# A change to a kernel

A Trainium2 kernel in raw Bass. Each change is traced through the code before it is run; then its result is given, and at the end why.

## The inputs

From the reference program:

~~~python
D_MODEL = 1024
BATCH = 1
SEQ = 512
DEPTH = 1
S5_GROUPS = 16
S5_GROUP_DIM = 16
S5_WIDTH = S5_GROUPS * S5_GROUP_DIM
S5_STATE = 64
S5_DT_MIN = 1e-3
S5_DT_MAX = 1e-1
MLSTM_HEADS = 4
MLSTM_HEAD_DIM = 96
MLSTM_WIDTH = MLSTM_HEADS * MLSTM_HEAD_DIM
MLSTM_CHUNK = 128
CONV_WIDTH = 4
FOX_HEADS = 6
FOX_HEAD_DIM = 64
FOX_WIDTH = FOX_HEADS * FOX_HEAD_DIM
FOX_BLOCK = 128
N_BRANCHES = 3
FFN_HIDDEN = -(-8 * D_MODEL // (3 * 256)) * 256
EPS = 1e-6
IN_SIZES = (S5_WIDTH,
            MLSTM_WIDTH,
            MLSTM_WIDTH,
            MLSTM_WIDTH,
            MLSTM_HEADS,
            MLSTM_HEADS,
            FOX_WIDTH,
            FOX_WIDTH,
            FOX_WIDTH,
            FOX_HEADS,
            N_BRANCHES * D_MODEL)
N_IN = S5_WIDTH + 3 * MLSTM_WIDTH + 2 * MLSTM_HEADS + 3 * FOX_WIDTH + FOX_HEADS + N_BRANCHES * D_MODEL
kernel_name = 'hybrid_s5_mlstm_fox_adaln'
~~~

The reference program's inputs, by name, type and shape:

~~~text
x: float32 [1, 512, 1024]
c: float32 [1, 1024]
mod_w: float32 [1, 1024, 6144]
mod_b: float32 [1, 6144]
norm1_g: float32 [1, 1024]
norm2_g: float32 [1, 1024]
w_in: float32 [1, 1024, 5646]
b_in: float32 [1, 5646]
s5_a_re: float32 [1, 16, 64]
s5_a_im: float32 [1, 16, 64]
s5_log_dt: float32 [1, 16]
s5_b_re: float32 [1, 16, 64, 16]
s5_b_im: float32 [1, 16, 64, 16]
s5_c_re: float32 [1, 16, 16, 64]
s5_c_im: float32 [1, 16, 16, 64]
s5_d: float32 [1, 256]
s5_w_glu: float32 [1, 256, 256]
mlstm_conv_w: float32 [1, 4, 384]
mlstm_conv_b: float32 [1, 384]
mlstm_wq: float32 [1, 4, 96, 96]
mlstm_wk: float32 [1, 4, 96, 96]
mlstm_norm_g: float32 [1, 384]
w_up_s5: float32 [1, 256, 1024]
w_up_mlstm: float32 [1, 384, 1024]
w_up_fox: float32 [1, 384, 1024]
w_out: float32 [1, 1024, 1024]
ffn_w1: float32 [1, 1024, 2816]
ffn_w3: float32 [1, 1024, 2816]
ffn_w2: float32 [1, 2816, 1024]
final_g: float32 [1024]
~~~

## The kernel

This version passes the check below. Parts that the changes do not touch are left out, as marked.

~~~python
import math
from contextlib import ExitStack
import concourse.bass as bass
from concourse import mybir
F32 = mybir.dt.float32
F32R = mybir.dt.float32r
I32 = mybir.dt.int32
ALU = mybir.AluOpType
ACT = mybir.ActivationFunctionType
AX = mybir.AxisListType
P = 128
D = 1024
KB = D // P
L = 512
NT = L // P
FF = 2816
NF = FF // P
EPS = 1e-6
S5W, GD, NST = 256, 16, 64
NS5 = S5W // GD * NST // P
MH, MD = 4, 96
MW = MH * MD
FH, FD = 6, 64
FW = FH * FD
NEG = -1.0e30
MAGIC = 1.5 * 2.0 ** 23
TWO_PI = 2.0 * math.pi
# ... lines 28 to 30 left out
TURN = 6.2831850
OFF_MQK = S5W
OFF_MI = S5W + 3 * MW
OFF_MF = OFF_MI + MH
OFF_FQ = OFF_MF + MH
OFF_FF = OFF_FQ + 3 * FW
OFF_G = OFF_FF + FH
NIN = OFF_G + 3 * D
A_CHUNKS = ([("u", i) for i in range(2)] + [("mqk", i) for i in range(3)] + [("f", 0)]
# ... lines 40 to 42 left out
NA = len(A_CHUNKS)
# ... lines 44 to 46 left out
VB = {"u": 0, "mqk": 2, "mv": 5, "mo": 8, "fq": 11, "fk": 14, "fv": 17, "g": 20}
S_F = A_CHUNKS.index(("f", 0))
S_UP = NA
S_OUT = S_UP + KB
# ... lines 51 to 53 left out
HEAD_PARTS = [(0, 0, 0, 96, 0), (1, 0, 96, 128, 0), (1, 1, 0, 64, 32),
              (2, 1, 64, 128, 0), (2, 2, 0, 32, 64), (3, 2, 32, 128, 0)]
PJ = [0, 512, 896, 1152]
def bcast(ap, n):
    return ap.unsqueeze(2).broadcast_to([ap.shape[0], ap.shape[1], n])
def build(nc, x, c, mod_w, mod_b, norm1_g, norm2_g, w_in, b_in, a_re, a_im, log_dt, b_re, b_im,
# ... lines 60 to 62 left out
    with es:
        base = (nc.sbuf_base + 127) // 128 * 128
        KiB = 1024
        def at(name, shape, dt, kib):
            return nc.alloc_sbuf_tensor_at(name, shape, dt, offset=base + int(kib * KiB))
        def sem(name):
            return es.enter_context(nc.semaphore(name))
        small = [0.0]
        def sm(name, cols, dt=F32, parts=P):
            t = at(name, [parts] + list(cols), dt, small[0])
            size = 4
            for n in cols:
                size *= n
            small[0] += (size + 31) // 32 * 32 / KiB
            return t
# ... lines 78 to 142 left out
        X = 131
# ... lines 144 to 156 left out
        Z = X + 29.5
# ... lines 158 to 194 left out
        XT = Z + 12.125
# ... lines 196 to 219 left out
        ps = [es.enter_context(nc.psum_tensor(f"bank{i}", [P, 512], F32)) for i in range(8)]
# ... lines 221 to 238 left out
        t_rows = sem("rows_transposed")
        t_cols = sem("columns_copied")
# ... lines 241 to 359 left out
        def w_high(s):
            return whi_3[:] if s == 3 else whi[:, s % 3]
        block = es.enter_context(nc.Block())
        def win_cols(kind, i):
            c0 = COL0[kind] + P * i
            return w_in[:, c0:c0 + P].rearrange("(k p) n -> p k n", p=P)
        def row_view(v, r):
            return v.rearrange("(r n) -> r n", n=P) if r > 1 else v.rearrange("(r n) -> r n", r=1)
# ... lines 368 to 374 left out
        SLOT_LOADS = {}
# ... lines 376 to 384 left out
        DVE_COLS = 1280
        PE_COLS = ((1280, 1792), (1792, 2048))
        C_AT, B_AT = 4, 5
        ANG_AT = {1: (0,), 2: (1, 2, 3), 5: (4, 5, 6, 7)}
        VIN_AT = (8, 10)
        KM_AT = (9, 12)
        Y5_AT = (14, 17)
        MQK_AT = [18 + 3 * h for h in range(MH)]
        FOX_AT = 31
        LATE = (2, 4, 3, 5)
        SLAB_T = 24
        LATE_AT = (26, 29, 32, 41)
        LATE_BANK = (2, 2, 6, 7)
        H2_POOL = (2, 5)
        BT_BANK = (2, 3, 4, 7)
        VIN_BANK = ((3, 4), (2, 7))
        Y5_BANK = (3, 4)
        FBANK = (0, 1, 2, 3, 7, 4, 5, 0)
# ... lines 403 to 503 left out
        def _(pool):
# ... lines 505 to 516 left out
            T = nc.gpsimd.tensor_tensor
            nc.gpsimd.memset(hkr[:], 0.0).then_inc(s_const, 1)
            nc.gpsimd.memset(sst[:, :, :, 0:1], 0.0).then_inc(s_const, 1)
            def link(ins):
                steps[0] += 1
                ins.then_inc(pool_step, 1)
                pool.wait_ge(pool_step, steps[0])
            def c_(n):
                return sp[:, n]
            def tt(o, a, b, op):
                link(T(o, a, b, op))
            def ts(o, a, s1, s2, op0, op1=None):
                link(nc.gpsimd.tensor_scalar(o, a, s1, s2, op0, op1) if op1 is not None
                     else nc.gpsimd.tensor_scalar(o, a, s1, None, op0))
            def stt(o, a, s1, b, op0, op1):
                ts(c_(PT), a, s1, None, op0)
                tt(o, c_(PT), b, op1)
# ... lines 534 to 585 left out
        def _(act):
            steps = [0]
            def link(ins):
                steps[0] += 1
                ins.then_inc(act_step, 1)
                act.wait_ge(act_step, steps[0])
            A = nc.scalar.activation
# ... lines 593 to 612 left out
            def tables():
                act.wait_ge(s_ang, NS5)
                A(tab_s[:], tab_c[:], ACT.Sin, scale=TURN).then_inc(s_tab, 1)
                link(A(tab_c[:], tab_c[:], ACT.Abs))
                A(tab_c[:], tab_c[:], ACT.Sin, bias=halfpi[:, 0:1], scale=-TURN).then_inc(s_tab, 1)
            def hi(s):
                act.wait_ge(w_loaded[s % 4], SLOT_LOADS[s])
                if s >= 4:
                    act.wait_ge(w_mm, s - 2)
                if s == S_F:
                    A(w_high(s)[:, :, 0:10], raw[:, s % 4, :, 0:10], ACT.Copy)
                    A(w_high(s)[:, :, 32:36], raw[:, s % 4, :, 32:36], ACT.Copy).then_inc(w_hi, 1)
                else:
                    A(w_high(s), raw[:, s % 4], ACT.Copy).then_inc(w_hi, 1)
# ... lines 627 to 675 left out
            def fox_copy(n):
                t, h = divmod(n, FH)
                act.wait_ge(s_ft, n + 1)
                if n >= 2:
                    act.wait_ge(s_fv, n - 1)
                A(pt[:, n % 2, 0:P * (t + 1)], ps[5][:, 0:P * (t + 1)], ACT.Copy).then_inc(s_fc, 1)
            def fox_exp(n):
                t, h = divmod(n, FH)
                act.wait_ge(s_fm, n + 1)
                if n >= 3:
                    act.wait_ge(s_ft, n - 2)
                if n == 0:
                    act.wait_ge(s_mcol, 3)
                ln = P * (t + 1)
                A(pf[:, n % 3, 0:ln], ps[3 + n % 2][:, 0:ln], ACT.Exp, bias=nmx[:, n % 2:n % 2 + 1],
                  accum_out=rsum[:, n:n + 1]).then_inc(s_fe, 1)
            def fox_hi(t):
                act.wait_ge(s_foc, t + 1)
                A(yf_hi[:, :, t * P:(t + 1) * P], fox[:, :, t * P:(t + 1) * P], ACT.Copy).then_inc(s_yhi, 1)
            def row_copy(n):
                act.wait_ge(s_mrow, n + 1)
                ln = PE_COLS[n][1] - PE_COLS[n][0]
                A(modrow[:, n, 0:ln], ps[4 + n][0:1, 0:ln], ACT.Copy).then_inc(s_mrowc, 1)
# ... lines 699 to 715 left out
            def scaled(n):
                if n == 0:
                    act.wait_ge(s_gs2, 1)
                    act.wait_ge(s_x2t, KB)
                    act.wait_ge(s_up, 3 * KB)
                A(z_hi[:, n], xT[:, n], ACT.Copy, scale=gs2[:, n:n + 1]).then_inc(s_zhi, 1)
                A(x1g[:, n], xT[:, n], ACT.Copy, scale=gs2[:, n:n + 1]).then_inc(s_x1g, 1)
# ... lines 723 to 831 left out
            def hi4(s, need):
                act.wait_ge(w_loaded[s % 4], SLOT_LOADS[s])
                act.wait_ge(w_mm, need)
                A(whi4[:, s % 4], raw[:, s % 4], ACT.Copy).then_inc(w_hi, 1)
# ... lines 836 to 872 left out
            def silu_pair(i, u):
                n = i * 2 + u
                act.wait_ge(w_mm, n * 2 + (S_F1 + 1))
                A(sil[:, u], ps[2 * u][:], ACT.Silu).then_inc(s_sil, 1)
                act.wait_ge(s_act, n + 3)
                A(a_hi[:, bass.ds(n, 1), :].rearrange("p a b -> p (a b)"), aa[:, u], ACT.Copy).then_inc(s_ahi, 1)
# ... lines 879 to 886 left out
            def hi_w2(q):
                s = S_F2 + q
                nk = W2K[q % 3]
                act.wait_ge(w_loaded[s % 4], SLOT_LOADS[s])
                act.wait_ge(w_mm, s - 3)
                A(whi4[:, s % 4, 0:nk], raw[:, s % 4, 0:nk], ACT.Copy).then_inc(w_hi, 1)
            def square2(n):
                act.wait_ge(s_col, KB + n + 1)
                if n >= 2:
                    act.wait_ge(s_sqa, KB - 2 + max(1, n - 2))
                A(sq2[:, n % 2], xT[:, n], ACT.Square).then_inc(s_sq, 1)
# ... lines 898 to 920 left out
        def _(dve):
            V = nc.vector
            steps = [0]
            def link(ins):
                steps[0] += 1
                ins.then_inc(dve_step, 1)
                dve.wait_ge(dve_step, steps[0])
# ... lines 928 to 943 left out
            def vectors():
                dve.wait_ge(t_rows, 2)
                V.tensor_copy(vec[:], ps[6][:, 0:P]).then_inc(t_cols, 1)
                dve.wait_ge(t_cols, 2)
                fq0 = V_BIN + VB["fq"]
                V.tensor_scalar(bq8[:], vec[:, fq0:fq0 + 3], FD ** -0.5, None, ALU.mult).then_inc(s_halfb, 1)
                V.tensor_scalar(ngh[:], vec[:, V_NG:V_NG + 3], 0.5, None, ALU.mult).then_inc(s_halfb, 1)
                g0, o0 = V_BIN + VB["g"], V_BIN + VB["mo"]
                V.tensor_scalar(hb[:, 0:24], vec[:, g0:g0 + 24], 0.5, None, ALU.mult).then_inc(s_halfb, 1)
                V.tensor_scalar(hb[:, 24:27], vec[:, o0:o0 + 3], 0.5, None, ALU.mult).then_inc(s_halfb, 1)
            def c_(n):
                return sp[:, n]
            are, aim, ldt = s5c[:, 0:8], s5c[:, 32:40], s5c[:, 64:72]
            def tt(o, a, b, op):
                link(V.tensor_tensor(o, a, b, op))
            def ts(o, a, s1, s2, op0, op1=None):
                link(V.tensor_scalar(o, a, s1, s2, op0, op1) if op1 is not None
                     else V.tensor_scalar(o, a, s1, None, op0))
            def stt(o, a, s1, b, op0, op1):
                link(V.scalar_tensor_tensor(out=o, in0=a, scalar=s1, in1=b, op0=op0, op1=op1))
# ... lines 964 to 996 left out
            def angles(i):
                r = tab_c[:, i]
                ts(r, tpos[:], sp[:, THP, i:i + 1], MAGIC, ALU.mult, ALU.add)
                ts(r, r, MAGIC, None, ALU.subtract)
                stt(r, tpos[:], f_hi[:, i:i + 1], r, ALU.mult, ALU.subtract)
                stt(r, tpos[:], sp[:, TLO, i:i + 1], r, ALU.mult, ALU.add)
                V.tensor_scalar(r, r, -0.5, 0.5, ALU.max, ALU.min).then_inc(s_ang, 1)
# ... lines 1004 to 1026 left out
            def per_state(n, w):
                return bcast(c_(n), w)
            def times(o, a, re, im, minus_im, tx, ty, w):
                V.tensor_tensor(tx[:, 0], a[:, 0], per_state(re, w), ALU.mult)
                V.tensor_tensor(tx[:, 1], a[:, 1], per_state(re, w), ALU.mult)
                V.tensor_tensor(ty[:, 0], a[:, 1], per_state(minus_im, w), ALU.mult)
                link(V.tensor_tensor(ty[:, 1], a[:, 0], per_state(im, w), ALU.mult))
                return V.tensor_tensor(o, tx[:], ty[:], ALU.add)
            def b_block(j):
                if j == 3:
                    dve.wait_ge(s_s5w, 16 * 6)
                    link(times(bbar[:], bsrc[:], CR, CI, NCI, bx, by, GD))
                else:
                    link(times(bbar[:], bbar[:], AR, QQ, NAI, bx, by, GD))
                V.tensor_tensor(bpad[:, :, :, j].rearrange("n q i g p -> n (q i) g p"),
                                bbar[:].rearrange("n q i p -> n (q i) p").unsqueeze(2).broadcast_to([P, 16, 2, GD]),
                                bmask[:, 0].rearrange("n (g p) -> n g p", p=GD).unsqueeze(1).broadcast_to([P, 16, 2, GD]),
                                ALU.mult).then_inc(s_bpad, 1)
            def c_masked():
                dve.wait_ge(s_ct, 1)
                dve.wait_ge(s_bpad, 4)
                for q in range(2):
                    V.tensor_tensor(dall[:, q, :, 0, :], ps[5][:, 256 * q:256 * q + 256].rearrange("n (i p) -> n i p", p=32),
                                    bmask[:, q].unsqueeze(1).broadcast_to([P, NS5, 32]), ALU.mult).then_inc(s_ctc, 1)
            def c_power(k):
                dve.wait_ge(s_ctc, k + 1)
                times(dall[:, :, :, k], dall[:, :, :, k - 1], AR, NAI, QQ, dx, dy, 32).then_inc(s_ctc, 1)
# ... lines 1054 to 1074 left out
            def lo(s):
                dve.wait_ge(w_hi, s + 1)
                if s == S_F:
                    V.tensor_tensor(w_high(s)[:, :, 64:74], raw[:, s % 4, :, 0:10],
                                    w_high(s)[:, :, 0:10].bitcast(F32), ALU.subtract)
                    V.tensor_tensor(w_high(s)[:, :, 96:100], raw[:, s % 4, :, 32:36],
                                    w_high(s)[:, :, 32:36].bitcast(F32), ALU.subtract).then_inc(w_lo, 1)
                else:
                    V.tensor_tensor(wlo[:, s % 4], raw[:, s % 4], w_high(s).bitcast(F32),
                                    ALU.subtract).then_inc(w_lo, 1)
            def mod_halves(half):
                k0 = 4 * half
                dve.wait_ge(s_mod1, half + 1)
                pair = modc[:, 0:16].rearrange("p (v k) -> p v k", k=KB)[:, :, k0:k0 + 4]
                V.tensor_tensor(pair, ps[7 - half][:, 0:16].rearrange("p (v k) -> p v k", k=KB)[:, :, k0:k0 + 4],
                                vec[:, V_MOD:V_MOD + 16].rearrange("p (v k) -> p v k", k=KB)[:, :, k0:k0 + 4],
                                ALU.add).then_inc(s_modc, 1)
                dve.wait_ge(s_modc, 2 * half + 1)
                V.scalar_tensor_tensor(out=gs1[:, k0:k0 + 4], in0=modc[:, 8 + k0:12 + k0], scalar=1.0,
                                       in1=vec[:, V_N1 + k0:V_N1 + k0 + 4], op0=ALU.add, op1=ALU.mult
                                       ).then_inc(s_modc, 1)
                dve.wait_ge(s_modc, 2 * half + 2)
# ... lines 1097 to 1129 left out
            def s5_scan(ut):
                dve.wait_ge(s_rot, ut + 1)
                for i in range(4):
                    decay = sp[:, M4, 4 * ut + i:4 * ut + i + 1].broadcast_to([P, P])
                    cols = slice(i * P, (i + 1) * P)
                    for q in range(2):
                        ins = V.tensor_tensor_scan(rsc[:, q, cols], decay, pp[:, q, cols], 0.0, ALU.mult, ALU.add)
                ins.then_inc(s_scan, 1)
            def s5_back(ut):
                dve.wait_ge(s_scan, ut + 1)
                co = tab_c[:, 4 * ut:4 * ut + 4].rearrange("p i c -> p (i c)")
                si = tab_s[:, 4 * ut:4 * ut + 4].rearrange("p i c -> p (i c)")
                V.tensor_tensor(pp[:, 0], co, rsc[:, 0], ALU.mult)
                V.tensor_tensor(pq[:, 0], si, rsc[:, 1], ALU.mult)
                V.tensor_tensor(pp[:, 1], si, rsc[:, 0], ALU.mult)
                link(V.tensor_tensor(pq[:, 1], co, rsc[:, 1], ALU.mult))
                for q in range(2):
                    a, b = (w[:, q].rearrange("p (i c) -> p i c", c=P)[:, :, 0:P - 1] for w in (pp, pq))
                    ins = V.tensor_tensor(sst[:, q, 4 * ut:4 * ut + 4, 1:P], a, b, ALU.add if q else ALU.subtract)
                ins.then_inc(s_state, 1)
            def d_diagonal(ut):
                dve.wait_ge(s_kc, ut + 1)
                for i in range(4 * ut, 4 * ut + 4):
                    ins = V.scalar_tensor_tensor(out=hkr[:, i], in0=ident[:], scalar=s5c[:, 104 + i:105 + i],
                                                 in1=hkr[:, i], op0=ALU.mult, op1=ALU.add)
                ins.then_inc(s_hd, 1)
# ... lines 1156 to 1168 left out
            def m_rows():
                dve.wait_ge(s_rt, 1)
                link(V.tensor_scalar(negr[:], ones[0:36, 0:1].broadcast_to([36, L]), 0.0, None, ALU.mult))
                link(V.tensor_copy(negr[0:MH, :], negm[:]))
                link(V.tensor_tensor(negr[32:36, :], negm[:], negr[0:MH, :].bitcast(F32), ALU.subtract))
                link(V.tensor_scalar(sel[:], ones[:, 0:1].broadcast_to([P, 10]), 0.0, None, ALU.mult))
                link(V.tensor_copy(sel[0:10, :], ident[0:10, 0:10]))
                for r in (32, 64):
                    link(V.tensor_copy(sel[r:r + 10, :], ident[r:r + 10, r:r + 10]))
                V.tensor_copy(sel[96:106, :], ident[96:106, 96:106]).then_inc(s_rows_m, 1)
            def conv(i):
                dve.wait_ge(s_evac, A_CHUNKS.index(("mqk", i)) + 1)
                def wc(tap):
                    return vec[:, V_CW + 3 * tap + i:V_CW + 3 * tap + i + 1]
# ... lines 1183 to 1193 left out
            def m_args(h):
                dve.wait_ge(s_ms, NT * h + 1)
                if h:
                    dve.wait_ge(s_mnum, h)
                for j in range(NT):
                    V.tensor_scalar(pm[:, PJ[j]:PJ[j] + L - P * j], ps[6][:, P * j:L], gt[:, j, h:h + 1], 0.0,
                                    ALU.add, ALU.min).then_inc(s_md, 1)
            def m_weight(h):
                for j in range(NT):
                    dve.wait_ge(s_ms, NT * h + j + 1)
                    dve.wait_ge(s_me, NT * h + j + 1)
                    b, c0 = m_bank[j]
                    w = pm[:, PJ[j]:PJ[j] + L - P * j]
                    V.tensor_tensor(w, w, ps[b][:, c0:c0 + L - P * j], ALU.mult).then_inc(s_mp, 1)
            def m_head(h):
                dve.wait_ge(s_mnum, h + 1)
                if h == 0:
                    dve.wait_ge(s_emt, 1)
                num = ps[5][:, 0:NT * (MD + 1)].rearrange("p (t n) -> p t n", n=MD + 1)
                den = num[:, :, MD]
                link(V.scalar_tensor_tensor(out=mden[:, 0], in0=den, scalar=-1.0, in1=emt[:, :, h],
                                            op0=ALU.mult, op1=ALU.max))
                link(V.tensor_tensor(mden[:, 0], den, mden[:, 0], ALU.max))
                link(V.reciprocal(mden[:, 1], mden[:, 0]))
                V.tensor_tensor(hall[:, :, MD * h:MD * h + MD], num[:, :, 0:MD], bcast(mden[:, 1], MD),
                                ALU.mult).then_inc(s_mh, 1)
            hall16 = hall[:].rearrange("p t (h n) -> p (t h) n", n=MD)
            def m_variance():
                dve.wait_ge(s_mh, MH)
                link(V.tensor_tensor(msq[:], hall[:], hall[:], ALU.mult))
                V.tensor_reduce(mrms[:], msq[:].rearrange("p t (h n) -> p (t h) n", n=MD), AX.X,
                                ALU.add).then_inc(s_mvar, 1)
            def m_norm():
                dve.wait_ge(s_mstd, 1)
                link(V.reciprocal(mrms[:], mrms[:]))
                V.tensor_tensor(hall16, hall16, bcast(mrms[:], MD), ALU.mult).then_inc(s_mn, 1)
            def m_out(i):
                dve.wait_ge(s_mt, i + 1)
                V.scalar_tensor_tensor(out=hm[:, i], in0=mo[:, i], scalar=1.0, in1=ps[(2, 7, 2)[i]][:],
                                       op0=ALU.add, op1=ALU.mult).then_inc(s_hm, 1)
# ... lines 1234 to 1250 left out
            def fox_max(n):
                t, h = divmod(n, FH)
                b = ps[3 + n % 2]
                dve.wait_ge(s_fs, n + 1)
                if n >= 2:
                    dve.wait_ge(s_fe, n - 1)
                link(V.tensor_tensor(b[:, P * t:P * t + P], b[:, P * t:P * t + P], negmask[:], ALU.add))
                V.tensor_reduce(nmx[:, n % 2:n % 2 + 1], b[:, 0:P * (t + 1)], AX.X, ALU.max,
                                negate=True).then_inc(s_fm, 1)
            def fox_out(t):
                dve.wait_ge(s_fe, FH * (t + 1))
                link(V.reciprocal(rinv[:, FH * t:FH * t + FH], rsum[:, FH * t:FH * t + FH]))
                dve.wait_ge(s_fv, FH * (t + 1))
                if t:
                    dve.wait_ge(s_fot, t)
                else:
                    dve.wait_ge(s_nft, NT)
                V.tensor_tensor(fo[:].rearrange("p (h n) -> p h n", n=FD),
                                ps[6][:, 0:FW].rearrange("p (h n) -> p h n", n=FD),
                                bcast(rinv[:, FH * t:FH * t + FH], FD), ALU.mult).then_inc(s_fo, 1)
            def fox_out_copy(t):
                dve.wait_ge(s_fot, t + 1)
                V.tensor_copy(fox[:, :, t * P:(t + 1) * P],
                              ps[5][:, 0:FW].rearrange("p (i n) -> p i n", n=P)).then_inc(s_foc, 1)
            def fox_lo(t):
                dve.wait_ge(s_yhi, 5 + t + 1)
                sl = slice(t * P, (t + 1) * P)
                V.tensor_tensor(yf_lo[:, :, sl], fox[:, :, sl], yf_hi[:, :, sl].bitcast(F32),
                                ALU.subtract).then_inc(s_ylo, 1)
            def merge_lo(n):
                dve.wait_ge(s_mhi, n + 1)
                V.scalar_tensor_tensor(out=m_lo[:, n], in0=mt[n % 2][:, 0], scalar=0.5,
                                       in1=m_hi[:, n].bitcast(F32), op0=ALU.mult,
                                       op1=ALU.subtract).then_inc(s_mlo, 1)
            def gated(n):
                if n >= 2:
                    dve.wait_ge(s_mhi, n - 1)
                    dve.wait_ge(s_mlo, n - 1)
                dve.wait_ge(w_mm, S_UP + n + 1)
                m0, banks = mt[n % 2], ((0, 1, 2), (3, 4, 7))[n % 2]
                for b in range(3):
                    V.scalar_tensor_tensor(out=m0[:, b], in0=gates[:, 8 * b + n], scalar=1.0,
                                           in1=ps[banks[b]][:], op0=ALU.add, op1=ALU.mult).then_inc(s_up, 1)
                for b in (1, 2):
                    dve.wait_ge(*((s_up, 3 * (n + 1)) if b == 1 else (s_sum, 2 * n + 1)))
                    V.tensor_tensor(m0[:, 0], m0[:, 0], m0[:, b], ALU.add).then_inc(s_sum, 1)
            def residual(n, bank, g0):
                V.scalar_tensor_tensor(out=xT[:, n], in0=ps[bank][:], scalar=modc[:, g0 + n:g0 + n + 1],
                                       in1=xT[:, n], op0=ALU.mult, op1=ALU.add).then_inc(s_col, 1)
# ... lines 1300 to 1313 left out
            def late_columns(g):
                dve.wait_ge(s_mcol, g + 1)
                m0 = 8 * LATE[g]
                ins = V.tensor_tensor(modc[:, m0:m0 + 8], ps[LATE_BANK[g]][:, 0:8],
                                      vec[:, V_MOD + m0:V_MOD + m0 + 8], ALU.add)
                ins.then_inc(s_late, 1)
                if LATE[g] == 4:
                    dve.wait_ge(s_late, g + 1)
                    V.scalar_tensor_tensor(out=gs2[:], in0=modc[:, 32:40], scalar=1.0, in1=vec[:, V_N2:V_N2 + 8],
                                           op0=ALU.add, op1=ALU.mult).then_inc(s_gs2, 1)
            def scaled_lo(n):
                dve.wait_ge(s_zhi, n + 1)
                V.scalar_tensor_tensor(out=z_lo[:, n], in0=xT[:, n], scalar=gs2[:, n:n + 1],
                                       in1=z_hi[:, n].bitcast(F32), op0=ALU.mult, op1=ALU.subtract
                                       ).then_inc(s_zlo, 1)
# ... lines 1329 to 1437 left out
                    fox_out_copy(2)
                    fox_out(3)
                    fox_out_copy(3)
                    for tt_ in range(NT):
                        fox_lo(tt_)
                n = t - S_UP - 3
                if 0 <= n < KB:
                    if n:
                        merge_lo(n - 1)
                    if n < KB - 1:
                        gated(n)
                    else:
                        merge_lo(n)
                for q in range(max(0, 3 * (t - SLAB_T)), min(32, 3 * (t - SLAB_T) + 3)):
                    add_slab(q)
                for g in range(4):
                    if t == LATE_AT[g] + 2:
                        late_columns(g)
                n = t - S_OUT - 3
                if 0 <= n < KB:
                    if n == 0:
                        dve.wait_ge(s_late, 1)
                        dve.wait_ge(s_x2c, KB)
                    dve.wait_ge(w_mm, S_OUT + n + 1)
                    residual(n, n % 2, 16)
                    if n:
                        scaled_lo(n - 1)
            def lo4(s):
                dve.wait_ge(w_hi, s + 1)
                V.tensor_tensor(wlo[:, s % 4], raw[:, s % 4], whi4[:, s % 4].bitcast(F32),
                                ALU.subtract).then_inc(w_lo, 1)
            def shift_times_w(w):
                s = S_F1 + w
                dve.wait_ge(w_loaded[s % 4], SLOT_LOADS[s])
                dve.wait_ge(s_late, 3)
                for k in range(KB):
                    if k == 0:
                        ins = V.tensor_scalar(sacc[:, w], raw[:, s % 4, k], modc[:, 24:25], None, ALU.mult)
                    else:
                        ins = V.scalar_tensor_tensor(out=sacc[:, w], in0=raw[:, s % 4, k],
                                                     scalar=modc[:, 24 + k:25 + k], in1=sacc[:, w], op0=ALU.mult,
                                                     op1=ALU.add)
                    if k < KB - 1:
                        link(ins)
                ins.then_inc(s_shw, 1)
            for n in range(S_F1 - 3 - S_OUT, KB):
                dve.wait_ge(w_mm, S_OUT + n + 1)
                residual(n, n % 2, 16)
                scaled_lo(n - 1)
                if n == KB - 3:
                    shift_times_w(0)
                    dve.wait_ge(s_shw, 1)
                    lo4(S_F1)
                    shift_times_w(1)
                if n == KB - 2:
                    dve.wait_ge(s_shw, 2)
                    lo4(S_F1 + 1)
            scaled_lo(KB - 1)
            lo4(S_F1 + 2)
            def h2_lo(k):
                dve.wait_ge(s_hf, k + 1)
                V.scalar_tensor_tensor(out=h_lo[:, k], in0=htmp[:, k % 4], scalar=modc[:, 24 + k:25 + k],
                                       in1=h_hi[:, k].bitcast(F32), op0=ALU.add, op1=ALU.subtract
                                       ).then_inc(s_hlo, 1)
            dve.wait_ge(s_std, 2)
            V.reciprocal(rstd[:], rstd[:]).then_inc(s_rr, 1)
            lo4(S_F1 + 3)
            dve.wait_ge(s_rbs, 1)
            for k in range(KB):
                dve.wait_ge(s_x1g, k + 1)
                if k >= 4:
                    dve.wait_ge(s_hf, k - 3)
                    dve.wait_ge(s_hlo, KB + k - 3 - sum(j <= k - 4 for j in H2_POOL))
                V.tensor_tensor(htmp[:, k % 4], x1g[:, k], rbs[:], ALU.mult).then_inc(s_h2, 1)
                if k and k - 1 not in H2_POOL:
                    h2_lo(k - 1)
                if k == 5:
                    dve.wait_ge(s_shc, 1)
                    V.tensor_copy(bcol[:], ps[6][:, 0:2]).then_inc(s_shb, 1)
            h2_lo(KB - 1)
            for w in range(2):
                dve.wait_ge(w_mm, S_F1 + w + 1)
                V.tensor_tensor(zt[:, w], ps[(4, 7)[w]][:], rbs[:], ALU.mult).then_inc(s_zt, 1)
            lo4(S_F1 + 4)
            dve.wait_ge(s_sil, 1)
            dve.wait_ge(s_zt, 2)
            V.scalar_tensor_tensor(out=aa[:, 0], in0=zt[:, 1], scalar=bcol[:, 1:2], in1=sil[:, 0], op0=ALU.add,
                                   op1=ALU.mult).then_inc(s_act, 1)
            dve.wait_ge(s_act, 3)
            dve.wait_ge(s_ahi, 1)
            V.tensor_tensor(a_lo[:, 0], aa[:, 0], a_hi[:, 0].bitcast(F32), ALU.subtract).then_inc(s_alo, 1)
            lo4(S_F1 + 5)
            def act_product(n, u, dst):
                dve.wait_ge(s_sil, n + 1)
                dve.wait_ge(w_mm, n * 2 + (S_F1 + 2))
                V.tensor_tensor(aa[:, u], sil[:, u], ps[2 * u + 1][:], ALU.mult).then_inc(s_act, 1)
                dve.wait_ge(s_act, n + 3)
                dve.wait_ge(s_ahi, n + 1)
                V.tensor_tensor(dst(a_lo), aa[:, u], dst(a_hi).bitcast(F32), ALU.subtract).then_inc(s_alo, 1)
            act_product(1, 1, lambda a: a[:, 1])
            lo4(S_F1 + 6)
            lo4(S_F1 + 7)
            with dve.Fori(1, NF // 2 - 1) as i:
                for u in range(2):
                    n = i * 2 + u
                    act_product(n, u, lambda a: a[:, bass.ds(n, 1), :].rearrange("p a b -> p (a b)"))
                    for w in range(2):
                        s = S_F1 + 4 + 2 * u + w
                        dve.wait_ge(w_hi, i * 4 + (s + 1))
                        V.tensor_tensor(wlo[:, s % 4], raw[:, s % 4], whi4[:, s % 4].bitcast(F32),
                                        ALU.subtract).then_inc(w_lo, 1)
            def lo_w2(q):
                s = S_F2 + q
                nk = W2K[q % 3]
                dve.wait_ge(w_hi, s + 1)
                V.tensor_tensor(wlo[:, s % 4, 0:nk], raw[:, s % 4, 0:nk], whi4[:, s % 4, 0:nk].bitcast(F32),
                                ALU.subtract).then_inc(w_lo, 1)
            def column2(n):
                dve.wait_ge(w_mm, S_F2 + 3 * (n + 1))
                residual(n, 4 + n % 2, 40)
            for n in (NF - 2, NF - 1):
                act_product(n, n % 2, lambda a: a[:, n])
                if n == NF - 2:
                    lo_w2(0)
                    lo_w2(1)
            for q in range(2, 24):
                lo_w2(q)
                if q % 3 == 0 and q >= 6:
                    column2(q // 3 - 2)
            column2(KB - 2)
            column2(KB - 1)
            dve.wait_ge(s_gf, 16)
            for t in range(NT):
                dve.wait_ge(s_fin, t + 1)
                V.tensor_tensor(otok[:, t, 0:512], ps[FBANK[t]][:], gfin[:, 0:512], ALU.mult).then_inc(s_og, 1)
            dve.wait_ge(s_std, 3)
            V.reciprocal(rstd[:], rstd[:]).then_inc(s_std, 1)
            dve.wait_ge(s_std, 4)
            for t in range(NT):
                dve.wait_ge(s_fin, NT + t + 1)
                V.scalar_tensor_tensor(out=otok[:, t, 512:D], in0=ps[FBANK[NT + t]][:], scalar=rstd[:, t:t + 1],
                                       in1=gfin[:, 512:D], op0=ALU.mult, op1=ALU.mult).then_inc(s_ot, 1)
        @block.tensor
        def _(pe):
            mm = nc.tensor.matmul
            tr = nc.tensor.transpose
            def split_mm(dst, w_h, w_l, m_h, m_l, first, last):
                mm(dst, w_h, m_l, start=first, stop=False)
                mm(dst, w_h, m_h, start=False, stop=False)
                return mm(dst, w_l, m_h, start=False, stop=last)
            pe.wait_ge(s_const, 5)
            pe.wait_ge(s_rows, 80)
            pe.wait_ge(s_ldt, 1)
            tr(ps[4][:, 0:P], rows2[:], ident[:]).then_inc(t_rows, 1)
            def turn_vectors():
                pe.wait_ge(s_rows1, 16 * len(ROWS1))
                tr(ps[6][:, 0:P], rows1[:], ident[:]).then_inc(t_rows, 1)
            def mod_rows(k):
                pe.wait_ge(s_cf, 1)
                pe.wait_ge(t_cols, 1)
                pe.wait_ge(s_mod0[k], 16)
                for n, (c0, c1) in enumerate(PE_COLS):
                    ins = mm(ps[4 + n][0:1, 0:c1 - c0], cf[:, k:k + 1], (modA, modB)[k // 4][:, k % 4, c0:c1],
                             start=(k == 0), stop=(k == KB - 1))
                    if k == KB - 1:
                        ins.then_inc(s_mrow, 1)
            def x_transposes(k):
                pe.wait_ge(s_xn, NT)
                if k >= 4:
                    pe.wait_ge(s_xnc, k - 3)
                for t in range(NT):
                    ins = tr(ps[k % 4][:, t * P:(t + 1) * P], xtok[:, t, k * P:(k + 1) * P], ident[:])
                ins.then_inc(s_xt, 1)
            def keep_clock(n, bank=6):
                for _ in range(n):
                    mm(ps[bank][:, 0:2 * P], ident[:], ones[:].unsqueeze(1).broadcast_to([P, 2, P]),
                       start=True, stop=True)
            def mod_columns(bank, cols):
                for i in cols:
                    mm(ps[bank][:, i:i + 1], macc1st[:, i * P:(i + 1) * P], ones[:, 0:1], start=True, stop=True)
            def mod_row_columns(bank, n, cols):
                for i in cols:
                    c0 = i * P - PE_COLS[n][0]
                    ins = mm(ps[bank][:, i:i + 1], modrow[:, n, c0:c0 + P], ones[0:1, 0:1], start=True, stop=True)
                return ins
            def b_transposes(g):
                q, ut = divmod(g, 2)
                pe.wait_ge(s_bpad, 4)
                for j in range(4):
                    ins = tr(ps[BT_BANK[g]][:, j * P:(j + 1) * P],
                             bpad[:, q, 4 * ut + j].rearrange("n j g p -> n (j g p)"), ident[:])
                ins.then_inc(s_bt, 1)
            keep_clock(7)
            for k in range(KB):
                mod_rows(k)
                if k == 1:
                    turn_vectors()
                if 1 <= k < 5:
                    x_transposes(2 * k - 2)
                    x_transposes(2 * k - 1)
            pe.wait_ge(t_cols, 2)
            pe.wait_ge(s_modd, 1)
            mod_columns(7, range(0, 4))
            pe.wait_ge(s_modd, 2)
            mod_columns(7, range(8, 10))
            pe.wait_ge(s_mrowc, 1)
            mod_row_columns(7, 0, range(10, 12)).then_inc(s_mod1, 1)
            mod_row_columns(6, 0, range(12, 14))
            pe.wait_ge(s_modd, 3)
            mod_columns(6, range(4, 8))
            pe.wait_ge(s_mrowc, 2)
            mod_row_columns(6, 1, range(14, 16)).then_inc(s_mod1, 1)
            keep_clock(2, 3)
            def c_transposes():
                pe.wait_ge(s_s5w, 16 * 6)
                for q in range(2):
                    for ut in range(2):
                        c0 = (2 * q + ut) * P
                        ins = tr(ps[5][:, c0:c0 + P], cdup[:, q, ut].rearrange("p a b -> p (a b)"), ident[:])
                ins.then_inc(s_ct, 1)
            def s5_in(ut):
                if ut == 0:
                    pe.wait_ge(s_u4, 16 * 16)
                    pe.wait_ge(s_btc, 4)
                for i in range(4 * ut, 4 * ut + 4):
                    for q in range(2):
                        ins = mm(ps[VIN_BANK[ut][q]][:, (i % 4) * P:(i % 4 + 1) * P], bT[:, q, i, :], u4[:, i],
                                 start=True, stop=True)
                ins.then_inc(s_vin, 1)
            def s5_lags(ut):
                pe.wait_ge(s_ctc, 5)
                pe.wait_ge(s_brep, 1)
                if ut:
                    pe.wait_ge(s_kc, 1)
                for i in range(4 * ut, 4 * ut + 4):
                    for q in range(2):
                        ins = mm(ps[5][:, (i % 4) * P:(i % 4 + 1) * P],
                                 bpad[:, q, i].rearrange("n j g p -> n (j g p)"),
                                 dall[:, q, i, 0:4, :].rearrange("n k p -> n (k p)"), start=(q == 0), stop=(q == 1))
                ins.then_inc(s_km, 1)
            def s5_y(ut):
                pe.wait_ge(s_state, ut + 1)
                pe.wait_ge(s_hd, ut + 1)
                pe.wait_ge(s_const, 8)
                pe.wait_ge(s_ctc, 6)
                for i in range(4 * ut, 4 * ut + 4):
                    dst = ps[Y5_BANK[ut]][:, (i % 4) * P:(i % 4 + 1) * P]
                    for q in range(2):
                        mm(dst, dall[:, q, i, 1:5, :].rearrange("n k p -> n (k p)"), sst[:, q, i],
                           start=(q == 0), stop=False)
                    ins = mm(dst, hkr[:, i], u4[:, i], start=False, stop=True)
                ins.then_inc(s_ymm, 1)
            def v_transposes(v):
                pe.wait_ge(s_evac, A_CHUNKS.index(("mv", 0)) + v + 1)
                if v:
                    pe.wait_ge(s_vc, v)
                for t in range(NT):
                    ins = tr(ps[6][:, t * P:(t + 1) * P], vtmp[:, v % 2, t * P:(t + 1) * P], ident[:])
                ins.then_inc(s_vt, 1)
            def m_qk(h):
                pe.wait_ge(s_cx, 3)
                pe.wait_ge(s_small, 16 * 15)
                if h:
                    pe.wait_ge(s_mqkc, 2 * h)
                else:
                    pe.wait_ge(s_rot, 2)
                    pe.wait_ge(s_kc, 2)
                if h >= 2:
                    pe.wait_ge(s_mh, h - 1)
                if h == 3:
                    pe.wait_ge(s_late, 1)
                parts = [(e, part[1]) for e, part in enumerate(HEAD_PARTS) if part[0] == h]
                for q, bank in enumerate((2, 5)):
                    for n, (e, tile) in enumerate(parts):
                        ins = mm(ps[bank][0:MD, :], wqk[:, 6 * q + e, :], cx[:, tile], start=(n == 0),
                                 stop=(n == len(parts) - 1))
                ins.then_inc(s_mqk, 1)
            def m_scores(h):
                if h:
                    pe.wait_ge(s_md, NT * h)
                else:
                    pe.wait_ge(s_vc, 6)
                    pe.wait_ge(s_gt, 1)
                    pe.wait_ge(s_gelu, 2)
                    pe.wait_ge(s_rot, 2)
                    pe.wait_ge(s_rows_m, 1)
                mm(ps[6][:], sel[0:36, h:h + 1].broadcast_to([36, P]), negr[:], start=True, stop=True)
                pe.wait_ge(s_mqkc, 2 * (h + 1))
                if h:
                    pe.wait_ge(s_mp, NT * h)
                for j in range(NT):
                    b, c0 = {0: (3, 0), 1: (4, 0), 3: (4, 384), 2: (7, 0)}[j]
                    mm(ps[b][:, c0:c0 + L - P * j], kr[:, h % 2, j * P:(j + 1) * P], qr[:, h % 2, j * P:L],
                       start=True, stop=True).then_inc(s_ms, 1)
            def m_numerators(h):
                pe.wait_ge(s_mk, NT * (h + 1))
                pe.wait_ge(s_pad, 2)
                if h < MH - 1:
                    pe.wait_ge(s_mqkc, 2 * (h + 2))
                for t in range(NT):
                    for j in range(t + 1):
                        c0 = PJ[j] + P * (t - j)
                        ins = mm(ps[5][:, t * (MD + 1):(t + 1) * (MD + 1)], pm[:, c0:c0 + P], vm[:, j, h, :],
                                 start=(j == 0), stop=(j == t))
                ins.then_inc(s_mnum, 1)
            def glu(n):
                pe.wait_ge(s_wglu, 16)
                pe.wait_ge(s_y5l, 16 * 16)
                if n == 0:
                    pe.wait_ge(s_mqkc, 2 * MH)
                    pe.wait_ge(s_late, 2)
                else:
                    pe.wait_ge(s_mp, NT * MH)
                for k in range(2):
                    ins = mm(ps[(2, 7)[n]][:], wglu[:, k, n * P:(n + 1) * P],
                             y5[:, k].rearrange("p j c -> p (j c)"), start=(k == 0),
                             stop=(k == 1))
                ins.then_inc(s_glu, 1)
            def m_transposes(i):
                pe.wait_ge(s_mn, 1)
                pe.wait_ge(s_glut, 2)
                if i == 2:
                    pe.wait_ge(s_hm, 1)
                for t in range(NT):
                    ins = tr(ps[(2, 7, 2)[i]][:, t * P:(t + 1) * P], hall[:, t, i * P:(i + 1) * P], ident[:])
                ins.then_inc(s_mt, 1)
            def fox_score_pair(pair):
                t, i = divmod(pair, FH // 2)
                ln = P * (t + 1)
                pe.wait_ge(s_nft, t + 1)
                if pair:
                    pe.wait_ge(s_fe, 2 * pair)
                else:
                    pe.wait_ge(s_mp, NT * MH)
                    pe.wait_ge(s_evac, A_CHUNKS.index(("fk", 2)) + 1)
                tok = slice(t * P, (t + 1) * P)
                heads = [(ps[3 + e][:, 0:ln], slice(FD * e, FD * e + FD)) for e in range(2)]
                for e, (b, own) in enumerate(heads):
                    h = 2 * i + e
                    mm(b, sel[own, MH + h:MH + h + 1].broadcast_to([FD, P]), nft[own, t % 2, 0:ln],
                       start=True, stop=False)
                for b, own in heads:
                    mm(b, qf[own, i, tok], kf[own, i, 0:ln], start=False, stop=True).then_inc(s_fs, 1)
            def fox_transposes(n, outs):
                t, h = divmod(n, FH)
                pe.wait_ge(s_fe, n + 1)
                if n:
                    pe.wait_ge(s_fc, n)
                else:
                    pe.wait_ge(s_mh, MH)
                if outs:
                    pe.wait_ge(s_foc, outs)
                for j in range(t + 1):
                    ins = tr(ps[5][:, j * P:(j + 1) * P], pf[:, n % 3, j * P:(j + 1) * P], ident[:])
                ins.then_inc(s_ft, 1)
            def fox_pv(n):
                t, h = divmod(n, FH)
                pe.wait_ge(s_fc, n + 1)
                if h == 0:
                    pe.wait_ge(*((s_fo, t) if t else (s_late, 3)))
                for j in range(t + 1):
                    ins = mm(ps[6][:, FD * h:FD * h + FD], pt[:, n % 2, j * P:(j + 1) * P],
                             vf[:, j, FD * h:FD * h + FD], start=(j == 0), stop=(j == t))
                ins.then_inc(s_fv, 1)
            def fox_out_transposes(t, copied):
                pe.wait_ge(s_fo, t + 1)
                pe.wait_ge(s_fc, copied)
                if t == 3:
                    pe.wait_ge(s_foc, 3)
                for i in range(3):
                    ins = tr(ps[5][:, i * P:(i + 1) * P], fo[:, i * P:(i + 1) * P], ident[:])
                ins.then_inc(s_fot, 1)
            def mid_jobs(t):
                p = t - FOX_AT
                if 0 <= p - 3 < 12:
                    fox_pv(2 * (p - 3))
                if 0 <= p - 2 < 12:
                    fox_transposes(2 * (p - 2), max(0, (t - 36) // 3))
            def late_mod(g):
                pe.wait_ge(s_slabd, KB * (g + 1))
                pe.wait_ge(*((s_mqkc, 2 * 3), (s_mqkc, 2 * 4), (s_md, NT * MH), (s_hm, 2))[g])
                for i in range(KB):
                    ins = mm(ps[LATE_BANK[g]][:, i:i + 1], macc[g][:, i * P:(i + 1) * P], ones[:, 0:1],
                             start=True, stop=True)
                ins.then_inc(s_mcol, 1)
            def jobs(t):
                if t == C_AT:
                    c_transposes()
                if t == B_AT:
                    pe.wait_ge(s_modc, 3)
                    for g in range(4):
                        b_transposes(g)
                if t == 17:
                    pe.wait_ge(s_rt, 1)
                    pe.wait_ge(s_vc, 6)
                    for i in range(NT):
                        ins = tr(ps[6][:, i * 36:(i + 1) * 36], rt[:, i * P:(i + 1) * P], ident[0:36, 0:36])
                    ins.then_inc(s_rtt, 1)
                for ut in range(2):
                    if t == VIN_AT[ut]:
                        s5_in(ut)
                    if t == KM_AT[ut]:
                        s5_lags(ut)
                    if t == Y5_AT[ut]:
                        s5_y(ut)
                if 8 <= t < 14:
                    v_transposes(t - 8)
                for h in range(MH):
                    if t == MQK_AT[h]:
                        m_qk(h)
                    if t == MQK_AT[h] + 2:
                        m_scores(h)
                    if t == MQK_AT[h] + 5:
# ... lines 1851 to 1898 left out
            def x_again(n):
                if n == 0:
                    pe.wait_ge(s_foc, NT)
                    pe.wait_ge(s_x2, 16)
                else:
                    pe.wait_ge(s_x2c, n)
                for t in range(NT):
                    ins = tr(ps[6][:, t * P:(t + 1) * P], xtok2[:, t, n * P:(n + 1) * P], ident[:])
                ins.then_inc(s_x2t, 1)
# ... lines 1908 to 1931 left out
            def square_columns(src, first):
                for t in range(NT):
                    ins = mm(ps[5][:, t:t + 1], src[:, t * P:(t + 1) * P], ones[:, 0:1],
                             start=(first and t == 0), stop=(not first and t == NT - 1))
                return ins
# ... lines 1937 to 2032 left out
_INS = ["x", "c", "mod_w", "mod_b", "norm1_g", "norm2_g", "w_in", "b_in", "s5_a_re", "s5_a_im", "s5_log_dt",
# ... lines 2034 to 2036 left out
def kernel(**inputs):
# ... lines 2038 to 2043 left out
    for name in _INS:
        a = np.ascontiguousarray(inputs[name])
        arrays[f"in_{name}"] = a
        ap = nc.dram_tensor(f"in_{name}", a.shape, mb.dt.from_np(a.dtype), kind="ExternalInput").ap()
        args.append(ap if name in ("c", "final_g") else ap[0])
    out = nc.dram_tensor("out_trunk", (1, L, D), mb.dt.float32, kind="ExternalOutput").ap()
# ... lines 2050 to 2053 left out
~~~

## The check

Each version is built for the chip and then run in the instruction-level simulator with its race detector on. The run must end, and the outputs must be finite and agree with the reference within bounds. A version can fail by a data race, a semaphore race, a deadlock, NaN or inf, wrong values, a read of memory that it has not written, or a refusal by the build. The simulator fills memory that was never written with NaN and refuses most reads of bytes that still belong to an earlier tile. The race detector takes semaphore waits and drains, with what follows from them, as order. Queue order serves between TensorE's matmuls and transposes, except in the row-tile case below; on another engine it does not order a compute instruction's write after an earlier compute instruction's read, whatever the distance. It also counts as data races, when nothing orders them, two engines on one PSUM bank and 32-partition quadrant, reads included; two matmuls from different row tiles of one tiling mode into one bank and quadrant; and two Pool instructions in which different Q7 cores both read or both write the same 16 partitions, the cores being counted from each operand's start partition. A wait on an engine's compute instruction covers its earlier compute instructions. Most reads of SBUF or PSUM bytes last written under another tensor's name are refused, padding included.

## Change 1, to the kernel above

~~~diff
--- before.py
+++ after.py
@@ -1635,6 +1635,8 @@
                 if 1 <= k < 5:
                     x_transposes(2 * k - 2)
                     x_transposes(2 * k - 1)
+                if k in (5, 6):
+                    keep_clock(k - 4)
             pe.wait_ge(t_cols, 2)
             pe.wait_ge(s_modd, 1)
             mod_columns(7, range(0, 4))
@@ -1647,7 +1649,6 @@
             mod_columns(6, range(4, 8))
             pe.wait_ge(s_mrowc, 2)
             mod_row_columns(6, 1, range(14, 16)).then_inc(s_mod1, 1)
-            keep_clock(2, 3)
             def c_transposes():
                 pe.wait_ge(s_s5w, 16 * 6)
                 for q in range(2):
~~~

### Trace

1. The diff, hunk by hunk.
 - Hunk 1: inside `for k in range(KB)` on the tensor queue, `keep_clock(1)` is added at k=5 and `keep_clock(2)` at k=6. The default is `bank=6`, so these are one and two matmuls into `ps[6][:, 0:256]`. They read `ident` and `ones` and have no wait and no increment.
 - Hunk 2: `keep_clock(2, 3)`, two matmuls into `ps[3][:, 0:256]`, is removed after the second `s_mod1` increment.

2. Operands of the added matmuls. `ident[:]` is stationary and `ones` broadcast to `[P, 2, P]` is moving, which gives 256 fp32 columns (1 KiB, inside one 2 KiB bank). The same helper runs as `keep_clock(7)` before the loop, after `pe.wait_ge(s_const, 5)` and the transpose that reads `ident`. No name is new and no space grows, so the build has nothing new to refuse.

3. Open accumulation groups. `mod_rows(k)` accumulates over k=0..7 with `start=(k == 0)` into `ps[4][0:1, 0:512]` and `ps[5][0:1, 0:256]`. At k=5 and k=6 both groups are open. The filler has `start=True`, and the Trainium skill's PSUM page says this clears the written bits of the output's own bank and quadrants. That is bank 6, so the sums in banks 4 and 5 keep their bits.

4. What does bank 6 hold at k=5? Queue order is: `keep_clock(7)` into bank 6; k=0 `mod_rows(0)`; k=1 `mod_rows(1)`, then `turn_vectors()`, which does `tr(ps[6][:, 0:P], rows1[:], ident[:]).then_inc(t_rows, 1)` and brings `t_rows` to 2. Then come `x_transposes(0..7)` over k=1..4, in banks 0 to 3. Bank 6 therefore holds the transposed bias and norm vectors in columns 0:128 from k=1 onward.

5. Who reads them? `vectors()` on the vector engine: `dve.wait_ge(t_rows, 2)`, then `V.tensor_copy(vec[:], ps[6][:, 0:P]).then_inc(t_cols, 1)`, then `dve.wait_ge(t_cols, 2)`. The copy supplies the second `t_cols` increment. The new k=5 matmul writes columns 0:256 of that bank, over the 128 columns being read and on all four quadrants.

6. Does a wait before k=5 cover the copy? The tensor waits, with values:
 - `mod_rows(5)`: `s_cf` 1, `t_cols` 1, `s_mod0[5]` 16. Level 1 of `t_cols` is met by the earlier column copy; `s_mod0[5]` is met by a DMA's increment of 16.
 - `x_transposes(0..3)`: `s_xn` 4.
 - `x_transposes(4..7)`: `s_xnc` 1, 2, 3, 4, the last at k=4.
 - `turn_vectors`: `s_rows1`, a load.
 The only tensor wait for the copy is `pe.wait_ge(t_cols, 2)`, and it stands after the loop, ahead of the first old write to bank 6, `mod_row_columns(6, 0, range(12, 14))`. The two new groups are issued before it.

7. Could `s_xn` or `s_xnc` carry the order indirectly? That could come from increments on the vector queue after `vectors()`, or on an engine that waited for `t_cols` 2, for example. The incrementing lines and the call site of `vectors()` are left out. For the later counterpart, the vector engine itself executes `dve.wait_ge(s_x2c, KB)`, which suggests that the transposed-x copies run on another engine. No printed line gives the missing edge, and this stays an unseen dependence.

8. Consequence if the edge is missing. The filler can write bank 6 while the copy reads it. The PSUM page counts a tensor write and a vector read of one bank and quadrant as a collision, and the check counts it as a data race whatever the timing. If the filler ran first, `vec` would hold ones in place of biases. The k=6 pair repeats the hazard. At k=7 nothing is added.

9. The write after the loop. `mod_row_columns(6, ...)` and `mod_columns(6, ...)` overwrite with `start=True` on the same queue, and matmuls complete in program order, so filler data does not leak into the modulation columns.

10. The removal. `keep_clock(2, 3)` carried no wait and no increment, and its result in bank 3 had no printed reader. `s_mod1` still reaches 2 through the two retained increments. Later writers of bank 3 start their own groups. No wait loses its source, so no deadlock comes from this hunk.

11. Weighing. Legality, accumulation and semaphore counts hold. The fault in view is the unguarded write of bank 6 at k=5 against `V.tensor_copy(vec[:], ps[6][:, 0:P])`, with `pe.wait_ge(t_cols, 2)` placed too late. An unseen chain, for example through `s_xn` or `s_xnc`, could close it. The forecast is a data race on PSUM bank 6.

Verdict before the run: it fails with a data race (chance of passing: 36 in 100).

### Result

The version failed with a data race.

~~~text
PsumBankConflict: PSUM bank conflict (core 0): PE WRITE(bank6) and the earlier DVE READ(bank6) both use PSUM bank 6, partitions 0-31, and nothing orders them: the earlier instruction is DVE instruction #53 and engine PE is only synchronized with DVE instructions through #50.
Prior Instruction I-1813 : DVE TensorCopy wait:S[rows_transposed]>=2 out=[dt.float32@vec_52_set:[[128, 128], [1, 128]]] in=[dt.float32@bank6_set:[[512, 128], [1, 128]]]  update:S[columns_copied]++1
Current Instruction I-3231 :  PE Matmult out=[dt.float32@bank6_set:[[512, 128], [1, 256]]] in=[dt.float32@ones_51_set:[[128, 128], [0, 2], [1, 128]], dt.float32@ident_49_set:[[128, 128], [1, 128]]] start_tensor_calc=True stop_tensor_calc=True tile_size=(128, 128) tile_position=(0, 0) 
~~~

## Trying a fix

Steps 6 and 8 found this fault: DVE instruction #53, I-1813, is the bias copy; I-3231 is a filler in bank 6, and PE has order only through #50. The repair needs a free bank: bank 7 has no earlier printed use and needs no new wait.

~~~diff
--- before.py
+++ after.py
@@ -1637,5 +1637,5 @@
                     x_transposes(2 * k - 1)
                 if k in (5, 6):
-                    keep_clock(k - 4)
+                    keep_clock(k - 4, 7)
             pe.wait_ge(t_cols, 2)
             pe.wait_ge(s_modd, 1)
~~~

The tensor queue is printed in full here, and its first other use of bank 7 is mod_columns(7, range(0, 4)) after the loop. Those matmuls start their own groups on the same queue, and mod_halves reads only after s_mod1 reaches 1. Sums in banks 4 and 5 and all counts stay as they were. The remaining risk is a left-out vector or scalar access to bank 7 this early, which is unlikely. Chance of passing: 93 in 100.

The patched version passed the check.

The run confirms that the fillers in bank 7 remove the race, and that the forecast's guess about left-out lines, no conflicting early access there, holds; it was not run on a chip. The patch cures the fault, adds no order and keeps both hunks. "The repair needs a free bank" is too strong: `pe.wait_ge(t_cols, 2)` before the k=5 filler would likely order the accesses too.

## Why change 1 failed

The deciding rule, from the check and the Trainium skill's PSUM page: a tensor write and a vector read of one bank and quadrant need an order. Before the change `pe.wait_ge(t_cols, 2)` stood ahead of the next write to bank 6. The page reports an error and wrong read data on trn2 when the two overlap. A chip is therefore exposed; whether the accesses would meet there is not run.

The trace in hindsight. The forecast was right, and by the real cause. Steps 5 and 6 decided it. Step 7 left open an indirect order through `s_xn` or `s_xnc`, whose increments are on left-out lines, and guessed from `dve.wait_ge(s_x2c, KB)` at the engine; the message settles that doubt. Step 6's statement that the earlier column copy meets `t_cols` 1 also rested on a left-out line. Step 10 cleared the removal of `keep_clock(2, 3)`; the patched version keeps that removal and passes, though no run tested it alone.

To carry over. When filler matmuls are moved or added, check the bank that they write, a helper's default included, against every pending read or write of it by another engine in the same quadrants, and see whether a wait that orders that access stands before or after the new issue point.
